# A change to a kernel

A Trainium2 kernel in raw Bass. Each change is traced through the code before it is run; then its result is given, and at the end why.

## The inputs

From the reference program:

~~~python
D_MODEL = 1024
BATCH = 1
SEQ = 512
DEPTH = 1
CTX_LEN = 256
GRID_W = 64
N_MIXERS = 3
ALPHA = (2 * DEPTH) ** 0.25
BETA = (8 * DEPTH) ** -0.25
LN_EPS = 1e-6
RMS_EPS = 1e-6
N_MOD = 6
FFN_HIDDEN = -(-8 * D_MODEL // (3 * 256)) * 256
POOL_WINDOWS = (2, 4, 8, 16)
N_POOL_GROUPS = len(POOL_WINDOWS)
POOL_GROUP_DIM = D_MODEL // N_POOL_GROUPS
HGRN_HEAD_DIM = 128
HGRN_HEADS = D_MODEL // HGRN_HEAD_DIM
HGRN_CHUNK = 64
NA_HEAD_DIM = 64
NA_HEADS = D_MODEL // NA_HEAD_DIM
NA_ROWS = 8
NA_COLS = 16
NA_QBLOCK = 16
NA_KBAND = 32
N_POOL_LAYERS = len(range(0, DEPTH, N_MIXERS))
N_HGRN_LAYERS = len(range(1, DEPTH, N_MIXERS))
N_NA_LAYERS = len(range(2, DEPTH, N_MIXERS))
DEPTH_2 = 2
N_MIXERS_2 = 2
N_MLA_LAYERS = (DEPTH_2 + 1) // N_MIXERS_2
N_HYENA_LAYERS = DEPTH_2 // N_MIXERS_2
MLA_HEADS = 8
QK_NOPE_DIM = 128
QK_ROPE_DIM = 64
V_HEAD_DIM = 128
Q_LORA_RANK = 384
KV_LORA_RANK = 256
MLA_IN_DIM = Q_LORA_RANK + KV_LORA_RANK + QK_ROPE_DIM
ROPE_THETA = 10000.0
def setup_inputs(seed=0):
    out = dict(first_inputs(seed))
    for name, value in second_inputs(seed + 1).items():
        if name != "x":
            out[name + "_2"] = value
    return out
def setup_inputs(seed=0):
    import zlib
    import numpy as np
    out = dict(_drawn_inputs(seed))
    spreads = {}
    factors = {'pool_scale': 8.0,
     'mla_g_q_2': 8.0,
     'mla_g_kv_2': 8.0,
     'hy_freq_2': 3.381,
     'ln2_g_2': 2.762,
     'hy_d_bias_2': 2.853,
     'ln2_b_2': 5.025}
    for name, (base, spread) in spreads.items():
        noise = np.random.default_rng([zlib.crc32(name.encode()), seed]).standard_normal(out[name].shape)
        drawn = base * np.exp(spread * noise) if base else spread * noise
        out[name] = __import__('jax').numpy.asarray(drawn.astype(out[name].dtype))
    for name, factor in factors.items():
        out[name] = (out[name] * factor).astype(out[name].dtype)
    return out
~~~

## The kernel

This version passes the check below. Parts that the changes do not touch are left out, as marked.

~~~python
import math
from contextlib import ExitStack
import numpy as np
import concourse.bass as bass
from concourse import mybir
F32 = mybir.dt.float32
F32R = mybir.dt.float32r
I32 = mybir.dt.int32
ACT = mybir.ActivationFunctionType
ALU = mybir.AluOpType
AX_X = mybir.AxisListType.X
P = 128
# ... lines 13 to 16 left out
KF = FF // P
# ... lines 18 to 56 left out
class Signals:
    def __init__(self, new):
# ... lines 59 to 115 left out
        self.ln_scaled = new("ln_scaled")
        self.ln_hi = new("ln_hi")
        self.ln_lo = new("ln_lo")
        self.ln_scaled_x = new("ln_scaled_x")
        self.ln_keep = new("ln_keep")
# ... lines 121 to 200 left out
class Buffers:
    def __init__(self, nc, ctx):
        self.ps = ctx.enter_context(nc.psum_tensor("ps", [P, 8, 512], F32))
        low = -(-nc.sbuf_base // 64) * 64
        sb = Place(nc, low)
        self.X = sb("x_residual", [P, KD, T])
        table_at = sb.at + 4 * 4 * T
        self.AH = sb("act_hi", [P, KD, T], F32R)
        self.AL = sb("act_lo", [P, KD, T], F32R)
# ... lines 210 to 227 left out
        self.val = sb("n_values", [P, KD, T])
# ... lines 229 to 242 left out
        self.hx, self.hidn = self.val, self.x_sum
# ... lines 244 to 263 left out
        self.fwo = self.val[0:HY_W, :, :].rearrange("p (o d h) t -> p o d (h t)", o=2, d=2)
# ... lines 265 to 273 left out
        self.rc = sb("rope_consts", [P, 2])
        self.krh = sb("k_rope_hi", [P, T], F32R)
        self.krl = sb("k_rope_lo", [P, T], F32R)
        self.W0 = sb("rope_in", [P, 2, T])
        self.W1 = sb("rope_swapped", [P, T])
        self.KH = sb("k_hi", [P, 4, T], F32R)
        self.KL = sb("k_lo", [P, 4, T], F32R)
        self.VH = sb("v_hi", [P, 4, T], F32R)
        self.VL = sb("v_lo", [P, 4, T], F32R)
        self.PB = sb("probabilities", [P, 4, T])
        self.PTH = sb("probs_t_hi", [P, 4, T], F32R)
        self.PTL = sb("probs_t_lo", [P, 4, T], F32R)
        for parts in ((self.KH, self.KL), (self.PTH, self.PTL)):
            for e in range(2):
                self.w_slots.append(tuple(a[:, 2 * e:2 * e + 2, :].rearrange("p k t -> p (k t)") for a in parts))
        self.sm = sb("softmax_stats", [P, 4, 4])
        heads_at = sb.at
        self.LAT = sb("latents", [P, 6, T])
        self.posi = sb("positions", [P, T], I32)[:, :]
        self.turns = sb("rope_turns", [P, T])[:, :]
        self.sq2 = sb("rms_squares", [P, 2, T])
        assert sb.at <= nc.sbuf_usable_end
        sb = Place(nc, heads_at)
        self.OH = sb("heads_hi", [P, HEADS, T], F32R)
        self.OL = sb("heads_lo", [P, HEADS, T], F32R)
        assert sb.at <= nc.sbuf_usable_end
        sb = Place(nc, norm_at)
        self.FH = sb("dft_fwd_hi", [P, 16, P], F32R)
        self.FL = sb("dft_fwd_lo", [P, 16, P], F32R)
        self.KS = sb("hy_filter", [P, 4, T])
        sb.at = max(sb.at, stage_at)
        u_at = sb.at
        self.U = sb("hy_branches", [P, 24, T])
        self.IH = sb("dft_inv_hi", [P, 8, HALF], F32R)
        self.IL = sb("dft_inv_lo", [P, 8, HALF], F32R)
        y_at = sb.at
        self.raw_tabs = sb("dft_raw", [P, 2, 4 * T])
        sb = Place(nc, y_at)
        self.YH = sb("hy_product_hi", [P, 2, 4, T], F32R)
        self.YL = sb("hy_product_lo", [P, 2, 4, T], F32R)
        self.EV = sb("hy_even", [P, 2, T])
        assert max(sb.at, top) <= nc.sbuf_usable_end
        self.ZS = []
        for half in range(4):
            if half % 2 == 0:
                self.ZS.append((self.YH[:, 1], self.YL[:, 1]))
            else:
                sb = Place(nc, u_at + (16 if half == 1 else 8) * 4 * T)
                self.ZS.append(tuple(sb(f"hy_turned_{half}_{part}", [P, 4, T], F32R)[:, :, :]
                                     for part in ("hi", "lo")))
    def weights(self, c):
        return self.w_slots[WEIGHT_SLOTS[c][0]]
    def par(self, name, k=0):
        at, n = PARAMS[name]
        assert k < n
        return self.PV[:, at + k:at + k + 1]
    def par_all(self, name):
        at, n = PARAMS[name]
        return self.PV[:, at:at + n]
    def mod(self, i):
        return self.MOD[:, 8 * i:8 * i + 8]
    def norms(self):
        AFF, par_all = self.AFF, self.par_all
        return (
            (EPS_1, (AFF[:, 1, 0, :], AFF[:, 1, 1, :]), (AFF[:, 2, 0, :], AFF[:, 2, 1, :])),
            (EPS_1, (par_all("ln_g1"), par_all("ln_b1")), (ALPHA_2, AFF[:, 3, 1, :])),
            (EPS_2, (par_all("a_g0"), par_all("a_b0")), (ALPHA_2, AFF[:, 4, 1, :])),
            (EPS_2, (par_all("f_g0"), par_all("f_b0")), (ALPHA_2, AFF[:, 5, 1, :])),
            (EPS_2, (par_all("a_g1"), par_all("a_b1")), (ALPHA_2, AFF[:, 6, 1, :])),
            (EPS_2, None, (par_all("f_g1"), par_all("f_b1"))),
        )
MOD_ORDER = (1, 0, 2, 3, 4, 5)
MOD_LATE = 40
MOD_OWN, MOD_SHARED = 5, 4
MOD_READS = (16, 24, 40, 48)
BAND = P + 2 * PAD
BAND_AT = (0, P - PAD, 2 * P - PAD, T - BAND)
BAND_KIND = (0, 1, 1, 2)
LEAD = 5
WARM = (7, 7, 8)
# ... lines 354 to 363 stand in the diff
    return ((kind * 2 + parity) * 2 + k) * 2 + f
HEAD_WIDTHS = (2 * KQ * P, 2 * KQ * P, KQ * P, KQ * P, CHUNK, CHUNK)
def chunk_width(c):
    at = c - FIRST_CHUNK["mla_heads"]
    return HEAD_WIDTHS[at % 6] if 0 <= at < 6 * N_GROUPS else CHUNK
HELD = {FIRST_CHUNK["mla_heads"] + 6 * g + 2 + e: (e, g) for g in range(N_GROUPS) for e in range(4)}
HELD.update({FIRST_CHUNK["mla_out"] + 2 + e: (e, N_GROUPS) for e in range(2)})
def weight_slots():
    slots, last, at = [], [0, 0], 0
    for c in range(N_CHUNKS):
        if c in EXTRA:
            slots.append((2 + EXTRA[c], c - 2 - EXTRA[c]))
        elif c in HELD:
            slots.append((4 + HELD[c][0], 0))
        else:
            slots.append((at % 2, last[at % 2]))
            last[at % 2] = c + 1
            at += 1
    return slots
WEIGHT_SLOTS = weight_slots()
def down_tile(S, f, m):
    if m % 4 == 3:
        return S.w_used, FIRST_CHUNK[FFNS[f][1]] + (m + 1) * KF // 8
    return S.down_done, 6 * f + m + 1 - m // 4
def mod_places():
    own, every = MOD_OWN, MOD_OWN + MOD_SHARED
    slots = [t % every for t in range(own + every)] + [t % own for t in range(10)]
    slots += [t % every for t in range(MOD_LATE - len(slots))] + [own + (t + 2) % 3 for t in range(48 - MOD_LATE)]
    places, last = [], {}
    for t, slot in enumerate(slots):
        places.append((slot, slots[:t].count(slot), last.get(slot)))
        last[slot] = t
    return places
MOD_PLACES = mod_places()
MOD_BEHIND_TOKENS = 3 * MOD_OWN + MOD_SHARED + 10
class Chain:
    def __init__(self, sem):
        self.sem, self.n = sem, 0
    def mark(self, instruction):
        instruction.then_inc(self.sem, 1)
        self.n += 1
        return self.n
def tensor_program(PE, B, S):
    ps, AH, AL = B.ps, B.AH, B.AL
    def mm3(o, lh, ll, rh, rl, start, stop, **kw):
        PE.matmul(o, lh, rh, start=start, stop=False, **kw)
        PE.matmul(o, lh, rl, start=False, stop=False, **kw)
        return PE.matmul(o, ll, rh, start=False, stop=stop, **kw)
    def chunk(c):
        PE.wait_ge(S.w_lo, c + 1)
        return [part.rearrange("p (b m) -> p b m", m=P) for part in B.weights(c)]
    def linear(c, bank, rh, rl, at=None, amid=None):
        wh, wl = chunk(c)
        for k in range(KD):
            ins = mm3(ps[:, bank, :], wh[:, k, :], wl[:, k, :], rh[:, k, :], rl[:, k, :], k == 0, k == KD - 1)
            if k == at:
                amid(ins)
        ins.then_inc(S.w_used, 1)
    def three_with_norm(c, i):
        blocks = []
        for k in range(KD):
            PE.wait_ge(S.ln_hi, 8 * i + k + 1)
            for m in range(3):
                if k == 0:
                    blocks.append(chunk(c + m))
                for part in blocks[m]:
                    PE.matmul(ps[:, m, :], part[:, k, :], AH[:, k, :], start=(k == 0 and part is blocks[m][0]),
                              stop=False, skip_group_check=True)
            PE.wait_ge(S.ln_lo, 8 * i + k + 1)
            for m in range(3):
                ins = PE.matmul(ps[:, m, :], blocks[m][0][:, k, :], AL[:, k, :], start=False, stop=(k == KD - 1),
                                skip_group_check=True)
                if k == KD - 1:
                    ins.then_inc(S.w_used, 1)
    def taps(v):
        n, order, kind = unit_parts(v)
        for q in range(4):
            if v:
                PE.wait_ge(S.decayed, 4 * v - 3 + q)
            elif q % 2 == 0:
# ... lines 444 to 472 left out
    def pool_linear(cc):
        wh, wl = chunk(cc)
        for m in range(4):
# ... lines 476 to 480 left out
            for k in range(2):
                a = 2 * (m // 2) + k
                PE.wait_ge(S.diff_lo, 4 * cc + a + 1)
                ins = mm3(ps[:, POOL_BANKS[tile], :], wh[:, 2 * m + k, :], wl[:, 2 * m + k, :], AH[:, a, :], AL[:, a, :],
# ... lines 485 to 560 left out
    def norm(i):
        follows = AFTER_NORM[i]
        if follows is not None:
# ... lines 564 to 572 left out
        if follows is not None:
            keep_busy(c, 3)
        inverse_rows_of(i)
        if follows is not None:
# ... lines 577 to 588 left out
    def ffn(f, i):
# ... lines 590 to 593 left out
        for j in range(1, KF):
            u = j % 2
            if j == 1:
                PE.wait_ge(S.ln_scaled, 8 * i + 8)
            elif conv is None:
# ... lines 599 to 601 left out
            if j > 1:
                linear(base + 2 * j, 2 * u, AH, AL)
            if j >= 2:
                if conv is None:
# ... lines 606 to 608 left out
            linear(base + 2 * j + 1, 2 * u + 1, AH, AL)
        base = FIRST_CHUNK[down]
        after = i + 1
# ... lines 612 to 628 left out
    def attention():
# ... lines 630 to 645 left out
        PE.wait_ge(S.ln_scaled, 16)
        linear(base + 3, 3, AH, AL, 4, lambda ins: sum_squares(0))
        sum_squares(1)
        linear(base + 4, 4, AH, AL, 3, lambda ins: sum_squares(2))
        sum_squares(3)
        inverse_rows(0)
        linear(base + 5, 5, AH, AL, KQ - 1, lambda ins: ins.then_inc(S.norm_read, 1))
        sum_squares(4)
        base = FIRST_CHUNK["mla_heads"]
        def projected(c, t, bank):
            wh, wl = chunk(c)
            for k in range(KQ):
                ins = mm3(ps[:, bank, :], wh[:, t * KQ + k, :], wl[:, t * KQ + k, :], AH[:, k, :], AL[:, k, :],
# ... lines 659 to 673 left out
        for g in range(N_GROUPS):
# ... lines 675 to 693 left out
            for h in range(4):
                for k in range(KKV):
                    ins = mm3(ps[:, h, :], wh[:, h * KKV + k, :], wl[:, h * KKV + k, :], AH[:, KQ + k, :],
                              AL[:, KQ + k, :], k == 0, k == KKV - 1)
# ... lines 698 to 701 left out
            for q in range(4):
# ... lines 703 to 707 left out
                for k in range(KKV):
                    ins = mm3(ps[:, 4 + q, :], AH[:, KQ + k, cols], AL[:, KQ + k, cols],
# ... lines 710 to 766 left out
    def hyena():
        base = FIRST_CHUNK["hy_in"]
        def branches(low, high):
            for m in range(low, high):
                if m >= 4:
                    PE.wait_ge(S.branch, m - 3 if m < 6 else m - 1)
                linear(base + m, branch_bank(m), AH, AL)
# ... lines 774 to 834 left out
        PE.wait_ge(S.ln_scaled, 32)
# ... lines 836 to 876 left out
        for low in (0, 4):
            for m, (wh, wl) in enumerate(blocks):
                for k in range(low, low + 4):
                    PE.wait_ge(S.out_lo, k + 1)
                    ins = mm3(ps[:, OUT_BANKS[m], :], wh[:, k, :], wl[:, k, :], AH[:, k, :], AL[:, k, :],
# ... lines 882 to 885 left out
        out_linear("hy_out", 4, AH, AL, 2)
# ... lines 887 to 906 left out
def scalar_program(SC, B, S):
    ps, X, AH = B.ps, B.X, B.AH
# ... lines 909 to 922 left out
    def start():
# ... lines 924 to 958 left out
        def pool_in(low, high):
            for k in range(low, high):
                SC.activation(B.hx[:, k, :], X[:, k, :], ACT.Identity, bias=B.MOD[:, k:k + 1],
                              scale=B.AFF[:, 0, 0, k:k + 1]).then_inc(S.pool_in, 1)
        def diff_whole(k):
            SC.wait_ge(S.diff, k + 1)
            SC.activation(B.hx[:, k, :], B.hx[:, k, :], ACT.Identity,
                          bias=B.MOD[:, k:k + 1]).then_inc(S.diff_whole, 1)
        def diff_hi(k):
            SC.wait_ge(S.diff_whole, k + 1)
            if k >= 4:
                SC.wait_ge(S.w_used, 1)
            SC.activation(AH[:, k % 4, :], B.hx[:, k, :], ACT.Copy).then_inc(S.diff_hi, 1)
        w_hi(0)
        w_hi(1)
        copies(0)
        copies(1)
        SC.wait_ge(S.x_in, 16 * KD)
        SC.wait_ge(S.affine, 1)
        SC.wait_ge(S.fw_sums, 2)
        pool_in(0, 2)
        even_part(2, 0)
        pool_in(2, 4)
        even_part(2, 1)
        pool_in(4, KD)
        plus_part(2, 0)
        plus_part(2, 1)
        for k in range(KD):
            SC.activation(X[:, k, :], X[:, k, :], ACT.Copy, scale=ALPHA_1).then_inc(S.x_scaled, 1)
        copies(3)
        for k in range(4):
            diff_whole(k)
            diff_hi(k)
        for k in range(4, KD):
            diff_whole(k)
        copies(4)
        for k in range(4, KD):
            diff_hi(k)
        w_hi(2)
        copies(5)
        w_hi(3)
        def first_square(k):
            SC.wait_ge(S.ln_centred, k + 1)
            SC.activation(B.sq[:, k, :] if k < 4 else B.val[:, k, :], X[:, k, :], ACT.Square).then_inc(S.ln_square, 1)
        def first_hi(k):
            SC.wait_ge(S.ln_scaled, k + 1)
            SC.activation(AH[:, k, :], B.val[:, k, :], ACT.Identity,
                          bias=B.AFF[:, 1, 1, k:k + 1]).then_inc(S.ln_hi, 1)
        even_part(6, 0)
        SC.wait_ge(S.decayed, 32)
        w_hi(4)
        even_part(6, 1)
        first_square(0)
        first_square(1)
        plus_part(6, 0)
        first_square(2)
        first_square(3)
        plus_part(6, 1)
        for k in range(4, KD):
            first_square(k)
        even_part(7, 0)
        even_part(7, 1)
        SC.wait_ge(S.spectrum, 14)
        w_hi(5)
        plus_part(7, 0)
        first_hi(0)
        plus_part(7, 1)
        for k in range(1, 4):
            first_hi(k)
        SC.wait_ge(S.spectrum, 16)
        for k in range(4, KD):
            first_hi(k)
    def square(i, k):
        if k < LEAD:
            SC.wait_ge(S.ln_centred, KD + LEAD * (i - 1) + k + 1)
        else:
            SC.wait_ge(S.x_ready, 8 * i + k + 1)
        if k >= 4:
            SC.wait_ge(S.sq_added, 7 * i + max(k - 4, 1))
        SC.activation(B.sq[:, k % 4, :], X[:, k, :], ACT.Square).then_inc(S.ln_square, 1)
    def norm(i):
        eps, to_a, keep = B.norms()[i]
        square(i, 7)
        if AFTER_NORM[i] is not None:
            w_hi(FIRST_CHUNK[AFTER_NORM[i]] + 1)
            w_hi(FIRST_CHUNK[AFTER_NORM[i]] + 2)
# ... lines 1045 to 1062 stand in the diff
        layer = f - 1
        base = FIRST_CHUNK[up]
        def first(j):
            c, u = base + 2 * j, j % 2
            SC.wait_ge(S.w_used, c + 1)
            if conv is None:
                if j >= 2:
                    SC.wait_ge(S.hidden, j - 1)
                SC.activation(B.CG[:, u, :], ps[:, 2 * u, :], ACT.Silu).then_inc(S.gate, 1)
            else:
                if j >= 2:
                    SC.wait_ge(S.hidden, KF * f + j - 1)
                SC.activation(B.CA[:, u, :], ps[:, 2 * u, :], ACT.Copy,
                              scale=B.par(conv, 3 * j + 1)).then_inc(S.cv_mid, 1)
        def second(j):
            c, u = base + 2 * j + 1, j % 2
            if conv is None:
                return
            SC.wait_ge(S.w_used, c + 1)
            SC.activation(B.CG[:, u, :], ps[:, 2 * u + 1, :], ACT.Copy,
                          scale=B.par(conv, 3 * KF + 3 * j + 1)).then_inc(S.cv_mid, 1)
            if j == KF - 1:
                w_hi(FIRST_CHUNK[down] + 1)
            SC.wait_ge(S.cv_done, 44 * layer + 2 * j + 2)
            SC.activation(B.CG[:, u, :], B.CG[:, u, :], ACT.Silu).then_inc(S.gate, 1)
        w_hi(base + 4)
        first(0)
        w_hi(base + 5)
        if f == 0:
            for k in range(KD):
                SC.wait_ge(S.ln_scaled_x, k + 1)
                SC.activation(X[:, k, :], X[:, k, :], ACT.Identity,
                              bias=B.AFF[:, 2, 1, k:k + 1]).then_inc(S.ln_keep, 1)
        second(0)
        first(1)
        second(1)
        w_hi(base + 6)
        first(2)
        for j in range(3, KF):
            w_hi(base + 2 * j + 1)
            second(j - 1)
            w_hi(base + 2 * j + 2)
            first(j)
        second(KF - 1)
        base = FIRST_CHUNK[down]
        for k in range(KF):
            if k or conv is None:
                w_hi(base + k + 1)
            if k + 1 == 17:
                for t in range(LEAD):
                    square(2 * f + 1, t)
            elif k + 1 == 19:
                square(2 * f + 1, 5)
            elif k + 1 == 21:
                square(2 * f + 1, 6)
    def out_linear(name, i, first=0):
        base = FIRST_CHUNK[name]
        for m in range(first, KD):
            w_hi(base + m + 1)
            if m + 1 == 7:
                for t in range(LEAD + 1):
                    square(i, t)
        square(i, 6)
    def attention():
        base = FIRST_CHUNK["mla_in"]
        def lat_hi(m):
            SC.wait_ge(S.lat_norm, m + 1)
            SC.activation(AH[:, m, :], B.LAT[:, m, :], ACT.Copy).then_inc(S.lat_hi, 1)
        for m in range(6):
            if m in (0, 1, 5):
                w_hi(base + (4, 5, None, None, None, 6)[m])
            if m == 5:
                SC.wait_ge(S.norm_read, 1)
                for k in range(KQ):
                    lat_hi(k)
            SC.wait_ge(S.w_used, base + m + 1)
            SC.activation(B.LAT[:, m, :], ps[:, m, :], ACT.Copy).then_inc(S.lat, 1)
            if m < KQ + KKV:
                SC.wait_ge(S.lat, m + 1)
                if m >= 2:
# ... lines 1143 to 1171 left out
        for g in range(N_GROUPS):
            c = base + 6 * g
            def exponent(h, q):
# ... lines 1175 to 1178 left out
                SC.activation(B.PB[:, q, :], ps[:, q, :], ACT.Exp, bias=B.sm[:, q, 1:2], scale=SM_SCALE,
# ... lines 1180 to 1234 left out
    def hyena():
        base = FIRST_CHUNK["hy_in"]
        def mid(m):
# ... lines 1238 to 1240 left out
            SC.activation(B.U[:, m, :], ps[:, branch_bank(m), :], ACT.Copy,
                          scale=B.par("hy_short", 3 * m + 1)).then_inc(S.branch_mid, 1)
# ... lines 1243 to 1283 left out
        def out_hi(m):
# ... lines 1285 to 1287 left out
            SC.activation(AH[:, m, :], B.U[:, m, :], ACT.Copy).then_inc(S.out_hi, 1)
# ... lines 1289 to 1348 left out
def gpsimd_program(GP, B, S):
# ... lines 1350 to 1366 left out
    def start():
# ... lines 1368 to 1372 left out
        for k in range(4):
            GP.wait_ge(S.diff_hi, k + 1)
            GP.tensor_tensor(B.AL[:, k, :], B.hx[:, k, :], f32(B.AH[:, k, :]), ALU.subtract).then_inc(S.diff_lo, 1)
# ... lines 1376 to 1384 left out
    def norm(i):
        late = AFTER_NORM[i] is not None
# ... lines 1387 to 1475 left out
def vector_program(VE, B, S):
    ps, X, AH, AL = B.ps, B.X, B.AH, B.AL
# ... lines 1478 to 1488 left out
    def mod_tile(t):
# ... lines 1490 to 1493 left out
        VE.tensor_tensor_reduce(out=src, in0=src, in1=B.c_row[:, :], scale=1.0, scalar=0.0, op0=ALU.mult,
# ... lines 1495 to 1525 left out
    def start():
# ... lines 1527 to 1572 left out
                VE.wait_ge(S.plus_copied, 2 * v + f + 1)
                if v >= 2:
                    VE.wait_ge(S.spec_out[kind], 32 * (v // 2))
                VE.scalar_tensor_tensor(out=B.kspec[:, f, 2 * kind + 1, :], in0=B.even[:, f, :], scalar=2.0,
                                        in1=B.kspec[:, f, 2 * kind, :], op0=ALU.mult,
                                        op1=ALU.subtract).then_inc(S.bfly, 1)
        VE.wait_ge(S.hid, 4)
        VE.wait_ge(S.decay_in[0], 16)
        VE.wait_ge(S.silu_c, 1)
        for q in range(4):
            decay_tile(0, q)
            mod_tiles(q, q + 1)
        decays(1)
        mod_tiles(4, 9)
        butterfly(0)
        mod_tiles(9, 11)
        decays(2)
        mod_tiles(11, 15)
        butterfly(1)
        mod_tiles(15, 16)
        decays(3)
        mod_tiles(16, 20)
        butterfly(2)
        decays(4)
        mod_tiles(20, 21)
        for k in range(KD):
            difference(k)
        butterfly(3)
        mod_tiles(21, 24)
        decays(5)
        mod_tiles(24, 29)
        butterfly(4)
        for m in range(4):
            pooled_tile(m)
        mod_tiles(29, 31)
        for k in range(4, KD):
            VE.wait_ge(S.diff_hi, k + 1)
            VE.tensor_tensor(AL[:, k - 4, :], B.hx[:, k, :], f32(AH[:, k - 4, :]),
                             ALU.subtract).then_inc(S.diff_lo, 1)
        decays(6)
        mod_tiles(31, 33)
        for m in range(4, KD):
            pooled_tile(m)
        butterfly(5)
        mod_tiles(33, 37)
        decays(7)
        mod_tiles(37, MOD_LATE)
        VE.wait_ge(S.ln_mean, 1)
        for k in range(KD):
            VE.tensor_tensor(X[:, k, :], X[:, k, :], ps[:, 7, :], ALU.subtract).then_inc(S.ln_centred, 1)
        for k in range(1, KD):
            VE.wait_ge(S.ln_square, k + 1)
            if k > 1:
                VE.wait_ge(S.sq_added, k - 1)
            VE.tensor_tensor(B.sq_sum[:, :], B.sq[:, 0, :] if k == 1 else B.sq_sum[:, :],
                             B.sq[:, k, :] if k < 4 else B.val[:, k, :], ALU.add).then_inc(S.sq_added, 1)
        butterfly(6)
        VE.wait_ge(S.ln_turned, 1)
        VE.tensor_scalar(B.stat[:, 0, :], ps[:, 7, 0:4], EPS_1, None, ALU.add).then_inc(S.ln_stat, 1)
        norm(0, lambda: butterfly(7))
    def norm(i, amid=None):
        eps, to_a, keep = B.norms()[i]
        var, d2, sums = B.stat[:, 0, :], B.stat[:, 1, :], B.stat[:, 2:4, :].rearrange("p a b -> p (a b)")
        def shifted(k):
            return own.mark(VE.tensor_tensor(X[:, k, :], X[:, k, :], ps[:, 6, :], ALU.subtract))
        marks = {}
        early = 3
        if i:
            VE.wait_ge(S.ln_turned, i + 1)
            after(own.mark(VE.tensor_copy(sums, ps[:, 7, 0:8])))
            after(own.mark(VE.tensor_tensor(d2, B.stat[:, 3, :], B.stat[:, 3, :], ALU.mult)))
            VE.scalar_tensor_tensor(out=var, in0=B.stat[:, 2, :], scalar=eps, in1=d2, op0=ALU.add,
                                    op1=ALU.subtract).then_inc(S.ln_stat, 1)
            VE.wait_ge(S.ln_shift, i)
            for k in range(early):
                marks[k] = shifted(k)
        VE.wait_ge(S.ln_rstd, i + 1)
        gain, bias = to_a if to_a is not None else keep
        def scaled(k, columns, dst):
            return VE.scalar_tensor_tensor(out=dst, in0=X[:, k, :], scalar=columns[:, k:k + 1], in1=ps[:, RSTD_BANKS[i], :],
# ... lines 1653 to 1659 stand in the diff
                low(3)
                amid()
# ... lines 1662 to 1668 stand in the diff
                marks[k + early] = shifted(k + early)
        if i == 0:
            for k in range(KD):
                scaled(k, keep[0], X[:, k, :]).then_inc(S.ln_scaled_x, 1)
    def gather(i, done, banks, factor=None):
        def add(m):
            VE.wait_ge(*done(m))
            return VE.scalar_tensor_tensor(out=X[:, m, :], in0=ps[:, banks[m], :],
                                           scalar=1.0 if factor is None else factor[:, m:m + 1], in1=X[:, m, :],
                                           op0=ALU.mult, op1=ALU.add).then_inc(S.x_ready, 1)
        def add_square(k):
            VE.wait_ge(S.ln_square, 8 * i + k + 1)
            if k > 1:
                VE.wait_ge(S.sq_added, 7 * i + k - 1)
            VE.tensor_tensor(B.sq_sum[:, :], B.sq[:, 0, :] if k == 1 else B.sq_sum[:, :], B.sq[:, k % 4, :],
                             ALU.add).then_inc(S.sq_added, 1)
        VE.wait_ge(S.ln_keep, 8 * i)
        for m in range(LEAD):
            add(m)
            if m:
                VE.wait_ge(S.x_ready, 8 * i + m + 1)
                if m > 1:
                    after(total)
                ins = VE.tensor_tensor(B.x_sum[:, :], X[:, 0, :] if m == 1 else B.x_sum[:, :], X[:, m, :], ALU.add)
                if m == LEAD - 1:
                    ins.then_inc(S.x_sum, 1)
                else:
                    total = own.mark(ins)
        VE.wait_ge(S.ln_mean, i + 1)
        for k in range(KD):
            ins = VE.tensor_tensor(X[:, k, :], X[:, k, :], ps[:, 6, :], ALU.subtract)
            if k < LEAD:
                ins.then_inc(S.ln_centred, 1)
            else:
                own.mark(ins)
        after(own.n)
        add(5)
        for k in range(1, 6):
            add_square(k)
        add(6)
        VE.wait_ge(S.x_ready, 8 * i + 7)
        partial = own.mark(VE.tensor_tensor(B.x_sum[:, :], X[:, 5, :], X[:, 6, :], ALU.add))
        add_square(6)
        add(7)
        VE.wait_ge(S.x_ready, 8 * i + 8)
        after(partial)
        VE.tensor_tensor(B.x_sum[:, :], B.x_sum[:, :], X[:, 7, :], ALU.add).then_inc(S.y_sum, 1)
        add_square(7)
    def conv_taps(dst, bank, name, k):
        after(own.mark(VE.scalar_tensor_tensor(out=dst[:, 1:T], in0=ps[:, bank, 0:T - 1], scalar=B.par(name, k),
                                               in1=dst[:, 1:T], op0=ALU.mult, op1=ALU.add)))
        return VE.scalar_tensor_tensor(out=dst[:, 0:T - 1], in0=ps[:, bank, 1:T], scalar=B.par(name, k + 2),
                                       in1=dst[:, 0:T - 1], op0=ALU.mult, op1=ALU.add)
    def ffn(f, i):
        up, down, conv = FFNS[f]
        layer = f - 1
        base = FIRST_CHUNK[up]
        def first(j):
            if conv is None:
                return
            VE.wait_ge(S.cv_mid, 44 * layer + 2 * j + 1)
            conv_taps(B.CA[:, j % 2, :], 2 * (j % 2), conv, 3 * j).then_inc(S.cv_done, 1)
        def second(j):
            u = j % 2
            if conv is None:
                VE.wait_ge(S.gate, j + 1)
                VE.wait_ge(S.w_used, base + 2 * j + 2)
                VE.tensor_tensor(B.HF[:, u, :], B.CG[:, u, :], ps[:, 2 * u + 1, :], ALU.mult).then_inc(S.hidden, 1)
            else:
                VE.wait_ge(S.cv_mid, 44 * layer + 2 * j + 2)
                conv_taps(B.CG[:, u, :], 2 * u + 1, conv, 3 * KF + 3 * j).then_inc(S.cv_done, 1)
                VE.wait_ge(S.gate, KF * f + j + 1)
                VE.wait_ge(S.cv_done, 44 * layer + 2 * j + 1)
                VE.tensor_tensor(B.HF[:, u, :], B.CG[:, u, :], B.CA[:, u, :], ALU.mult).then_inc(S.hidden, 1)
            VE.wait_ge(S.hidden, KF * f + j + 1)
            after(own.mark(VE.tensor_copy(B.HH[:, j, :], B.HF[:, u, :])))
            VE.tensor_tensor(B.HL[:, j, :], B.HF[:, u, :], f32(B.HH[:, j, :]), ALU.subtract).then_inc(S.hidden_lo, 1)
        if f == 0:
            VE.wait_ge(S.spec_out[0], 128)
            VE.wait_ge(S.spec_out[1], 128)
# ... lines 1749 to 1758 left out
    def attention():
# ... lines 1760 to 1766 left out
        after(own.mark(VE.scalar_tensor_tensor(out=B.turns, in0=angle, scalar=-1.0, in1=angle,
                                               op0=ALU.mult, op1=ALU.max)))
# ... lines 1769 to 1780 left out
        def lat_lo(tiles):
            for m in tiles:
                VE.wait_ge(S.lat_hi, m + 1)
                VE.tensor_tensor(AL[:, m, :], LAT[:, m, :], f32(AH[:, m, :]), ALU.subtract).then_inc(S.lat_lo, 1)
# ... lines 1785 to 1872 left out
    def hyena():
# ... lines 1874 to 1936 left out
        def out_lo(m):
            VE.wait_ge(S.out_hi, m + 1)
            VE.tensor_tensor(AL[:, m, :], B.U[:, m, :], f32(AH[:, m, :]), ALU.subtract).then_inc(S.out_lo, 1)
# ... lines 1940 to 2042 left out
def sync_program(SP, B, S, a, out):
# ... lines 2044 to 2051 left out
    def modulation(low, high):
        for t in range(low, high):
            slot, _, before = MOD_PLACES[t]
            if before is not None:
# ... lines 2056 to 2119 left out
    SP.wait_ge(S.ln_keep, 32)
    for k in range(KD):
        SP.dma_start(a["x_spill"][k], B.X[:, k, :]).then_inc(S.x_spilled, 16)
    def filter_step(s):
# ... lines 2124 to 2126 left out
        else:
            SP.wait_ge(S.spec_out[0], 128)
            SP.wait_ge(S.spec_out[1], 128)
            SP.wait_ge(S.ln_lo, 32)
# ... lines 2131 to 2155 left out
    for k in range(KD):
        SP.wait_ge(S.ln_keep, 40 + k + 1)
# ... lines 2158 to 2161 left out
        S = Signals(lambda name: ctx.enter_context(nc.semaphore("s_" + name)))
        B = Buffers(nc, ctx)
        B.a = a
# ... lines 2165 to 2314 left out
~~~

## The check

Each version is built for the chip and then run in the instruction-level simulator with its race detector on. The run must end, and the outputs must be finite and agree with the reference within bounds. A version can fail by a data race, a semaphore race, a deadlock, NaN or inf, wrong values, a read of memory that it has not written, or a refusal by the build. The simulator fills memory that was never written with NaN and refuses most reads of bytes that still belong to an earlier tile.

## Change 1, to the kernel above

~~~diff
--- before.py
+++ after.py
@@ -354,10 +354,13 @@
 AFTER_NORM = ("up_1", "mla_in", "up_2", "hy_in", "up_3", None)
 OUT_BANKS = (0, 1, 2, 3, 0, 1, 4, 5)
 RSTD_BANKS = (7, 3, 3, 3, 3, 3)
+VALUE_BANKS = (4, 5, 7)
 POOL_BANKS = (7, 6) * 4
 EXTRA = {FIRST_CHUNK[name] + 2 + e: e for name in AFTER_NORM[:5] for e in range(2)}
 def f32(ap):
     return ap.bitcast(F32)
+def values(B, i, k):
+    return B.ps[:, VALUE_BANKS[k % len(VALUE_BANKS)], :] if i else B.val[:, k, :]
 def unit_parts(v):
     return v // 4, v % 4 // 2, v % 2
 def dft_block(kind, parity, k, f):
@@ -1045,18 +1048,19 @@
         if to_a is None:
             for k in range(KD):
                 SC.wait_ge(S.ln_scaled, 8 * i + k + 1)
-                SC.activation(X[:, k, :], B.val[:, k, :], ACT.Identity,
+                SC.activation(X[:, k, :], values(B, i, k), ACT.Identity,
                               bias=keep[1][:, k:k + 1]).then_inc(S.ln_keep, 1)
             return
         for k in range(KD + 1):
             if k < KD:
                 SC.wait_ge(S.ln_scaled, 8 * i + k + 1)
-                SC.activation(AH[:, k, :], B.val[:, k, :], ACT.Identity,
+                SC.activation(AH[:, k, :], values(B, i, k), ACT.Identity,
                               bias=to_a[1][:, k:k + 1]).then_inc(S.ln_hi, 1)
             if k == 6:
                 w_hi(FIRST_CHUNK[AFTER_NORM[i]] + 3)
             if k:
-                SC.activation(X[:, k - 1, :], B.val[:, k - 1, :], ACT.Identity, scale=keep[0],
+                SC.wait_ge(S.ln_lo, 8 * i + k)
+                SC.activation(X[:, k - 1, :], values(B, i, k - 1), ACT.Identity, scale=keep[0],
                               bias=keep[1][:, k - 1:k]).then_inc(S.ln_keep, 1)
     def ffn(f):
         up, down, conv = FFNS[f]
@@ -1653,7 +1657,7 @@
                                            op0=ALU.mult, op1=ALU.mult)
         def low(k):
             VE.wait_ge(S.ln_hi, 8 * i + k + 1)
-            VE.scalar_tensor_tensor(out=AL[:, k, :], in0=B.val[:, k, :], scalar=bias[:, k:k + 1],
+            VE.scalar_tensor_tensor(out=AL[:, k, :], in0=values(B, i, k), scalar=bias[:, k:k + 1],
                                     in1=f32(AH[:, k, :]), op0=ALU.add, op1=ALU.subtract).then_inc(S.ln_lo, 1)
         for k in range(KD + 1):
             if amid is not None and k == 4:
@@ -1662,7 +1666,11 @@
             if k < KD:
                 if i:
                     after(marks[k])
-                scaled(k, gain, B.val[:, k, :]).then_inc(S.ln_scaled, 1)
+                    if k >= len(VALUE_BANKS):
+                        VE.wait_ge(S.ln_keep, 8 * i + k - len(VALUE_BANKS) + 1)
+                        if to_a is not None:
+                            VE.wait_ge(S.ln_lo, 8 * i + k - len(VALUE_BANKS) + 1)
+                scaled(k, gain, values(B, i, k)).then_inc(S.ln_scaled, 1)
             if k and to_a is not None and not (i == 0 and k == 4):
                 low(k - 1)
             if i and k + early < KD:
~~~

### Trace

1. Hunks in order.
 - `VALUE_BANKS = (4, 5, 7)` and `values(B, i, k)`: for `i >= 1` a PSUM bank, for `i == 0` still `B.val`.
 - Scalar `norm`: the reads for `ln_keep` and `ln_hi` move to `values`; a wait on `ln_lo >= 8*i + k` comes before each keep.
 - Vector `low`: `in0` moves to `values`.
 - Vector `norm`: from `k >= 3`, waits on `ln_keep` and, with `to_a`, on `ln_lo`; `scaled` writes `values`.

2. Operand legality. `scaled` reads `X` in SBUF and `ps[:, RSTD_BANKS[i], :]`, so it has one PSUM tensor input, and writes 512 fp32, which is one bank of 2 KiB. `low` reads one PSUM tensor and `AH` in SBUF. The Trainium skill's PSUM page allows VectorE one PSUM tensor input and 4-byte writes, and both forms keep to that. ScalarE may read fp32 PSUM. GPSIMD gains no visible PSUM operand. No SBUF grows.

3. Who writes each value before it is read? For i = 1, k = 0: `scaled(0, gain, bank 4)` increments `ln_scaled` to 9. Scalar waits `ln_scaled >= 9`, then reads bank 4. For k = 2 the bank is 7, for k = 6 it is 4, for k = 7 it is 5. Writer and readers use the same function with the same i and k. For i = 0, `first_hi` reads `B.val`, and `scaled` with i = 0 still writes `B.val`: they match. In `ffn` with f = 0 the keep reads only `X`.

4. Can two engines meet in one bank? Bank 4, k = 0: Scalar hi(0) runs after `ln_scaled`; `low(0)` waits `ln_hi >= 9`; keep(0) waits `ln_lo >= 9`; `scaled(3)` waits `ln_keep >= 9` and `ln_lo >= 9`. Middle trip k = 5, bank 7: `k - 3 + 1 = 3`, so `ln_keep >= 11` and `ln_lo >= 11`, which cover the readers of k = 2. Last trip k = 7, bank 5: `ln_keep >= 13`, which is keep(4), the earlier user of bank 5. All accesses in one bank are serial. The skill says even read against read collides, and the added `ln_lo` wait in the scalar program closes exactly that pair.

5. Are the counts right? `ln_keep` gets 8 from the f = 0 feed-forward, then 8 per norm, so `8*i` is the base at norm i. `ln_lo` gets 8 per norm with `to_a`; for i = 0 the `low(3)` skipped in the loop at k = 4 is issued beside `amid()`. In norm 5 `to_a` is None, so only `ln_keep >= 40 + k - 2` is waited, and Scalar gives these one at a time. There hi and low do not exist, so keep alone is the reader.

6. Could the new waits close a cycle? Vector at k = 3 has issued scaled 0..2 and low 0..1. It needs keep(0), which Scalar issues at its k = 1, after hi(1) (needs scaled(1)) and `ln_lo >= 8i+1` (low(0)). Both are already issued. At k = 7 it needs keep(4), in Scalar's k = 5: it needs scaled(5) and low(4), both earlier. The `w_hi` at Scalar's k = 6 comes after keep(4) and so does not gate scaled(7). Scalar's last keep(7) needs low(7), issued in Vector's k = 8, which needs only hi(7). Does `w_hi(... + 3)` depend on keep(5)? It precedes it in both versions, and its slot entry is `(3, c - 3)`, an earlier chunk. No cycle.

7. Banks in use beside them. The shift row is bank 6, read by `shifted`. RSTD is bank 3 for i >= 1. `ps[:, 7, 0:8]` holds the turned sums, copied to `sums` at the start of Vector's norm with `after(...)`, before `scaled(2)` writes bank 7. `gather` reads banks 4 and 5 for m = 6 and 7 through `OUT_BANKS`; those adds precede the norm on VectorE, and `x_ready` and `y_sum` follow them. So the old contents are consumed first.

8. TensorE during and after the norm. `three_with_norm` writes banks 0, 1, 2. In `ffn`, `linear(base + 2 * j, 2 * u, ...)` and its partner use 0..3. For hyena, the waits `m - 3 if m < 6 else m - 1` fit reuse of low banks, though `branch_bank` is left out. Attention is the sharp case: `linear(base + 4, 4, AH, AL, 3, ...)` writes bank 4, and its printed waits name `ln_scaled` 16, not `ln_keep`. Could keep(6), which reads bank 4, still be running?

9. `linear` opens with `chunk(c)`: `PE.wait_ge(S.w_lo, c + 1)`, here base + 5. The hi part of that chunk is made by `w_hi(base+4)`, the first act of Scalar's `attention()` at m = 0, which stands after norm(1) and so after keep(6) and keep(7). The skill states ScalarE is a strict FIFO, and the low part subtracts the hi part, so `w_lo` at base + 5 follows it; the body that increments `w_lo` is left out. Bank 5 takes `base + 5`, whose `w_hi` is later still. Bank 7's last reader, keep(5), precedes hi(7) on Scalar, and TensorE waits `ln_hi` for k = 7.

10. Is strict FIFO enough for completion? The skill's FIFO line alone is about queue order. The distance helps: keep(7) is followed by a full weight conversion, a GPSIMD subtraction and a semaphore hop before the matmul. What remains is how the detector treats one engine's order, and the passing scalar code leans on that order elsewhere. For the matmul over old values, `start` at k = 0 overwrites, so nothing adds onto them.

11. `keep_busy(c, 3)` and `inverse_rows_of(i)` are issued before the rows that `ln_rstd` announces, or at least partly: `inverse_rows_of` follows `keep_busy`. Vector waits `ln_rstd >= i + 1` before its first value write, so those earlier TensorE writes are ordered. Lines 577 to 588 are left out and might hold further filler matmuls in some bank; nothing printed puts one in 4, 5 or 7.

12. Other users of `B.val`, such as `first_square`, `hx` and `fwo`, belong to the start or to the filter, and need no value from norms 1 to 5 in the printed lines. The fp32 values in PSUM equal those once in SBUF, so the results are unchanged.

13. Weighing: the bank protocol is serial, the counts agree and no cycle forms. The riskiest new access is TensorE's write of bank 4 in attention against keep(6), closed by `PE.wait_ge(S.w_lo, c + 1)` through `w_hi(base + 4)`. The leftover doubt is a bank conflict with unprinted TensorE lines. The forecast is a pass.

Verdict before the run: it passes the check (chance of passing: 77 in 100).

### Result

The version passed the check.

## Why change 1 passed

A near version failed with a data race:

~~~text
PsumBankConflict: PSUM bank conflict (core 0): Activation READ(ps) and the earlier DVE READ(ps) both use PSUM bank 4, partitions 0-31, and nothing orders them: the earlier instruction is DVE instruction #356 and engine Activation is only synchronized with DVE instructions through #355.
[cut]
~~~

From that version to this one:

~~~diff
--- before.py
+++ after.py
@@ -1060,4 +1060,5 @@
                 w_hi(FIRST_CHUNK[AFTER_NORM[i]] + 3)
             if k:
+                SC.wait_ge(S.ln_lo, 8 * i + k)
                 SC.activation(X[:, k - 1, :], values(B, i, k - 1), ACT.Identity, scale=keep[0],
                               bias=keep[1][:, k - 1:k]).then_inc(S.ln_keep, 1)
~~~

For norms 1 to 5 the change moves the scaled values from `B.val` in SBUF to PSUM banks 4, 5 and 7, where two reads can conflict. The easiest break is between `low(k - 1)` on VectorE and the keep on ScalarE. Both read `values(B, i, k - 1)`, so both touch one bank.

The line that keeps it right is `SC.wait_ge(S.ln_lo, 8 * i + k)`. The near version differs only by lacking it. Its message names an Activation READ and a DVE READ on bank 4, with Activation synchronized only through DVE #355 and the DVE read being #356.

The printed order fits. VectorE issues `scaled(1)`, then `low(0)`. ScalarE has waited for `ln_scaled` of k = 1 when it reaches keep(0), but nothing covers `low(0)`. The message does not name the loop index, so k = 0 is likely; keep(3) against `low(3)` has the same shape in bank 4.

The rule comes from the message and from the Trainium skill's PSUM page, which counts reads against reads in one bank and quadrant as a collision. In SBUF the same two reads had no PSUM bank to share. Reuse of a bank is held by the `ln_keep` and `ln_lo` waits before `scaled(k)` from k = 3; removing those was not run.

The trace in hindsight. The forecast was right. Step 4 decided it: it names the ScalarE and VectorE reads of one bank and the added `ln_lo` wait, which is the pair the near version's message reports. Its numbers recount: k = 5 in norm 1 waits for 11, and k = 7 for 13.

No step that the verdict rests on is false. Step 1 says too much with "each keep": the `ln_lo` wait stands only in the loop for norms with `to_a`, and the keeps of norm 5 have none, nor a `low` to wait for.

Steps 9 and 10 rest on left-out bodies: where `w_lo` is incremented, and that the low part is a GPSIMD subtraction. The distance that step 10 cites is not an order by itself; the order is the chain of step 9, from `w_hi(base + 4)` through `w_lo` to TensorE's wait. Step 11 rests on the left-out `keep_busy` and `inverse_rows_of` bodies, and step 7 on the left-out `gather` calls. The pass settles these doubts for the simulator only; the chip was not run.

To carry over. When values read by two engines move from SBUF to PSUM, check that every pair of accesses by different engines to one bank is ordered by a semaphore, two reads included, and that a bank's next write waits for all its earlier readers.
